# A change to a kernel

A Trainium2 kernel in Tile. Each change is traced through the code before it is run; then its result is given, and at the end why.

## The inputs

From the reference program:

~~~python
D_MODEL = 1024
BATCH = 1
SEQ = 256
DEPTH = 2
N_MIXERS = 2
N_ML_LAYERS = (DEPTH + 1) // 2
N_NSA_LAYERS = DEPTH // 2
RMS_EPS = 1e-6
LN_EPS = 1e-6
NEG_INF = -1e30
ML_INNER = 2 * D_MODEL
ML_HEADS = 4
ML_DH = ML_INNER // ML_HEADS
ML_CONV = 4
ML_QKV_BLK = 4
ML_NBLK = ML_INNER // ML_QKV_BLK
ML_CHUNK = 64
NSA_HEADS = 16
NSA_GROUPS = 4
NSA_HPG = NSA_HEADS // NSA_GROUPS
NSA_DK = 64
NSA_DV = 64
NSA_INNER = NSA_HEADS * NSA_DV
NSA_PROJ = NSA_HEADS * NSA_DK + 6 * NSA_GROUPS * NSA_DK + NSA_INNER + 3 * NSA_HEADS
ROPE_DIM = NSA_DK // 4
ROPE_THETA = 500000.0
CMP_BLOCK = 32
CMP_STRIDE = 16
CMP_HIDDEN = 2 * NSA_DK
SEL_BLOCK = 64
SEL_TOPK = 16
SEL_LOCAL = 2
SEL_FORCE = 1e9
SEL_Q_BLOCK = 16
WINDOW = 512
WIN_Q_BLOCK = 128
kernel_name = 'mlstm_nsa_interleaved_hybrid'
_drawn_inputs = setup_inputs
def setup_inputs(seed: int = 0) -> dict:
    key = jax.random.key(seed)
    ks = jax.random.split(key, 24)
    f32 = jnp.float32
    def nrm(k, shape, fan):
        return jax.random.normal(k, shape, f32) * fan ** -0.5
    def gain(k, shape):
        return 1.0 + 0.02 * jax.random.normal(k, shape, f32)
    def small(k, shape, s=0.02):
        return s * jax.random.normal(k, shape, f32)
    LM, LN = N_ML_LAYERS, N_NSA_LAYERS
    b_if = jnp.concatenate([small(ks[10], (LM, ML_HEADS), 0.1),
                            jnp.linspace(3.0, 6.0, ML_HEADS, dtype=f32)[None, :]
                            + small(ks[11], (LM, ML_HEADS), 0.01)], axis=-1)
    return {
        'x': jax.random.normal(ks[0], (BATCH, SEQ, D_MODEL), f32),
        'ml_norm': gain(ks[1], (LM, D_MODEL)),
        'ml_w_in': nrm(ks[2], (LM, D_MODEL, 2 * ML_INNER), D_MODEL),
        'ml_conv_w': nrm(ks[3], (LM, ML_CONV, ML_INNER), ML_CONV),
        'ml_conv_b': small(ks[4], (LM, ML_INNER)),
        'ml_w_q': nrm(ks[5], (LM, ML_NBLK, ML_QKV_BLK, ML_QKV_BLK), ML_QKV_BLK),
        'ml_w_k': nrm(ks[6], (LM, ML_NBLK, ML_QKV_BLK, ML_QKV_BLK), ML_QKV_BLK),
        'ml_w_v': nrm(ks[7], (LM, ML_NBLK, ML_QKV_BLK, ML_QKV_BLK), ML_QKV_BLK),
        'ml_w_if': nrm(ks[8], (LM, 3 * ML_INNER, 2 * ML_HEADS), 3 * ML_INNER),
        'ml_b_if': b_if,
        'ml_ln_w': gain(ks[12], (LM, ML_INNER)),
        'ml_skip': gain(ks[13], (LM, ML_INNER)),
        'ml_w_out': nrm(ks[14], (LM, ML_INNER, D_MODEL), ML_INNER),
        'nsa_norm': gain(ks[15], (LN, D_MODEL)),
        'nsa_w_in': nrm(ks[16], (LN, D_MODEL, NSA_PROJ), D_MODEL),
        'nsa_b_gate': small(ks[17], (LN, 3 * NSA_HEADS)),
        'nsa_cmp_pe': small(ks[18], (LN, 2, CMP_BLOCK, NSA_DK), 0.1),
        'nsa_cmp_w1': nrm(ks[19], (LN, 2, CMP_BLOCK * NSA_DK, CMP_HIDDEN), CMP_BLOCK * NSA_DK),
        'nsa_cmp_w2': nrm(ks[20], (LN, 2, CMP_HIDDEN, NSA_DK), CMP_HIDDEN),
        'nsa_w_out': nrm(ks[21], (LN, NSA_INNER, D_MODEL), NSA_INNER),
        'final_norm': gain(ks[22], (D_MODEL,)),
    }
def setup_inputs(seed=0):
    import zlib
    import numpy as np
    out = dict(_drawn_inputs(seed))
    spreads = {}
    factors = {'ml_conv_b': 3.558,
     'ml_ln_w': 5.882,
     'ml_skip': 8.0,
     'nsa_norm': 8.0,
     'nsa_b_gate': 22.888,
     'nsa_cmp_pe': 4.072,
     'final_norm': 8.0}
    for name, (base, spread) in spreads.items():
        noise = np.random.default_rng([zlib.crc32(name.encode()), seed]).standard_normal(out[name].shape)
        drawn = base * np.exp(spread * noise) if base else spread * noise
        out[name] = __import__('jax').numpy.asarray(drawn.astype(out[name].dtype))
    for name, factor in factors.items():
        out[name] = (out[name] * factor).astype(out[name].dtype)
    return out
~~~

## The kernel

This version passes the check below.

~~~python
from contextlib import ExitStack
import numpy as np
import concourse.bass as bass
import concourse.tile as tile
from concourse import mybir
from concourse._compat import with_exitstack
F32 = mybir.dt.float32
F32R = mybir.dt.float32r
AF = mybir.ActivationFunctionType
OP = mybir.AluOpType
AX = mybir.AxisListType
PSUM = bass.MemoryType.PSUM
P = 128
S = 256
D = 1024
KT = D // P
NH = 4
DH = 512
H2 = 16
G = 4
NEG = -1e30
F4 = 8
M2 = 6
SC = 6
LOOK = 2
PSB = {"ps": 2, "pt": 2, "px": 2, "acc0": 1, "acc1": 1}
WH = 4
WR = 4
PB = 5
PV = 5
KQ = 1
AHEAD = 3
ZT = 3
WARM = 8
ON_POOL = [(i, 1) for i in list(range(24)) + list(range(24, 48, 2))]
_C = {}
def _cols(table, items):
    o = 0
    for name, n in items:
        table[name] = (o, o + n)
        o += n
    return o
NC_C = _cols(_C, [
    ("bm", 32), ("selg", 64), ("maskt", P), ("mask2", 2 * P),
    ("ones", 2), ("cos", 16), ("sin", 16), ("cmask", 32), ("cany", 2), ("hmask", 4), ("oh", 512),
])
_A = {}
NC_A = _cols(_A, [
    ("wqk", 128), ("wv", 64), ("wkrep", 256), ("convw", 64), ("convb", 16), ("lnw", 16),
    ("skip", 16), ("bif", 2),
])
_B = {}
NC_B = _cols(_B, [("g", 8), ("pe", 32), ("w2k", P), ("w2v", 64), ("bg", 48)])
def constants():
    c = np.zeros((P, NC_C), np.float32)
    p = np.arange(P)
    def put(name, a):
        lo, hi = _C[name]
        c[:a.shape[0], lo:hi] = a.reshape(a.shape[0], hi - lo)
    put("bm", p[:, None] // 4 == np.arange(32)[None, :])
    selg = np.zeros((P, 2, 32))
    for j in range(4):
        for h in range(4):
            selg[32 * j + h, 0, h] = 1.0
            selg[32 * j + 4 + h, 1, h] = 1.0
    put("selg", selg)
    oh = np.zeros((64, 4, P))
    for h in range(4):
        oh[h, h] = oh[32 + h, h] = 1.0
    put("oh", oh)
    put("maskt", np.where(p[:, None] > p[None, :], NEG, 0.0))
    m = np.where(p[None, :] > p[:, None], NEG, 0.0)
    put("mask2", np.concatenate([0.0 * m, m], 1))
    put("ones", np.ones((P, 2)))
    pos = np.arange(S, dtype=np.float32)
    inv = np.float32(500000.0) ** (-np.arange(0, 16, 2, dtype=np.float32) / np.float32(16))
    ang = pos[:, None] * inv[None, :].astype(np.float32)
    tok = lambda a: a.reshape(2, P, -1).transpose(1, 0, 2)
    put("cos", tok(np.cos(ang)))
    put("sin", tok(np.sin(ang)))
    cc = np.arange(16)
    ok = (cc[None, :] * 16 + 31 <= np.arange(S)[:, None]) & (cc[None, :] < 15)
    put("cmask", tok(np.where(ok, 0.0, NEG)))
    put("cany", tok(ok.any(1, keepdims=True).astype(np.float32)))
    put("hmask", (p // 64 * 2 + p // 16 % 2)[:, None] == np.arange(4)[None, :])
    return c
def prep(x, ml_norm, ml_w_in, ml_conv_w, ml_conv_b, ml_w_q, ml_w_k, ml_w_v, ml_w_if, ml_b_if,
         ml_ln_w, ml_skip, ml_w_out, nsa_norm, nsa_w_in, nsa_b_gate, nsa_cmp_pe, nsa_cmp_w1,
         nsa_cmp_w2, nsa_w_out, final_norm):
    o = {}
    f = np.float32
    o["x"] = x[0]
    o["cst"] = constants()
    a = np.zeros((P, NC_A), f)
    def put(dst, tab, name, v):
        lo, hi = tab[name]
        dst[:v.shape[0], lo:hi] = v.reshape(v.shape[0], hi - lo)
    own = lambda w: w[0].reshape(16, 32, 4, 4).transpose(1, 3, 0, 2).reshape(P, 16, 4)
    put(a, _A, "wqk", np.concatenate([own(ml_w_q), own(ml_w_k)], 2))
    put(a, _A, "wv", own(ml_w_v))
    wk = ml_w_k[0].reshape(16, 32, 16).transpose(1, 0, 2)
    put(a, _A, "wkrep", np.repeat(wk[:, None], 4, 1).reshape(P, 256))
    chan = lambda v: v.reshape(-1, P).T
    put(a, _A, "convw", ml_conv_w[0].reshape(4, 16, P).transpose(2, 0, 1))
    put(a, _A, "convb", chan(ml_conv_b[0]))
    put(a, _A, "lnw", chan(ml_ln_w[0]))
    put(a, _A, "skip", chan(ml_skip[0]))
    o["pk0"] = np.concatenate([np.eye(P, dtype=f), chan(ml_norm[0])], 1)
    put(a, _A, "bif", ml_b_if[0].reshape(2, 4).T)
    o["pka"] = a
    wif = np.repeat(ml_w_if[0].reshape(3, 16, 32, 1, 4, 8), 4, 3).transpose(0, 2, 3, 1, 4, 5).reshape(3, P, 16, 4, 8)
    o["wif"] = np.concatenate([np.stack([wif[0], wif[1]], 2).reshape(P, 1024), wif[2].reshape(P, 512)], 1)
    o["wi1"] = ml_w_in[0].reshape(KT, P, 16, 256).transpose(2, 1, 0, 3).reshape(16 * P, 2048)
    o["wo1"] = ml_w_out[0].reshape(4, 4, P, 2, 512).transpose(3, 0, 2, 1, 4).reshape(8 * P, 2048)
    w = nsa_w_in[0]
    q, kc, vc, ks, vs, kw, vw, z, gl = np.split(w, np.cumsum([1024] + [256] * 6 + [1024]).tolist(), 1)
    def units(m):
        n = m.shape[1]
        return m.reshape(2, 4, P, n).transpose(0, 2, 1, 3).reshape(2 * P, 4 * n)
    cat = lambda *t: np.concatenate(t, 1)
    o["wi2"] = np.concatenate([units(cat(kc, vc)), units(cat(ks, kw)), units(q[:, :512]), units(q[:, 512:])], 0)
    o["wi2v"] = np.concatenate([units(cat(vs, gl[:, :24])), units(cat(vw, gl[:, 24:]))], 0)
    o["wi2z"] = z.reshape(KT, P, 4, 256).transpose(2, 1, 0, 3).reshape(4 * P, 2048)
    o["wo2"] = nsa_w_out[0].reshape(2, 4, P, 2, 512).transpose(3, 0, 2, 1, 4).reshape(4 * P, 2048)
    o["cw1"] = nsa_cmp_w1[0].reshape(2, 16, P, P).transpose(2, 0, 1, 3).reshape(P, 4096)
    b = np.zeros((P, NC_B), f)
    put(b, _B, "g", chan(nsa_norm[0]))
    put(b, _B, "pe", nsa_cmp_pe[0].reshape(2, 16, P).transpose(2, 0, 1))
    put(b, _B, "w2k", cat(nsa_cmp_w2[0, 0], nsa_cmp_w2[0, 0]))
    put(b, _B, "w2v", nsa_cmp_w2[0, 1])
    put(b, _B, "bg", np.repeat(nsa_b_gate[0][None], P, 0))
    o["pkb"] = b
    o["fng"] = np.repeat(final_norm[None], P, 0)
    return {k: np.ascontiguousarray(v) for k, v in o.items()}
@with_exitstack
def trunk(ctx, tc, a, out, dbg=None):
    nc = tc.nc
    dbg = dbg or {}
    sb = ctx.enter_context(tc.tile_pool(name="sb", bufs=1))
    layer = [ExitStack()]
    pool = [layer[0].enter_context(tc.tile_pool(name="s1", bufs=1))]
    pp = ctx.enter_context(tc.tile_pool(name="pp", bufs=1, space=PSUM))
    uid = [0]
    def tile_of(pl, shape, dt=F32, tag=None, bufs=1, name=None):
        uid[0] += 1
        n = f"{name or tag}_{uid[0]}"
        return pl.tile(shape, dt, tag=tag or n, bufs=bufs, name=n)
    def T(*x, **k):
        return tile_of(pool[0], *x, **k)
    def TS(*x, **k):
        return tile_of(sb, *x, **k)
    def PS(shape=(P, 512), tag="ps", name="ps"):
        uid[0] += 1
        return pp.tile(list(shape), F32, tag=tag, bufs=PSB[tag], name=f"{name}_{uid[0]}")
    f32 = lambda t: t.bitcast(F32)
    V, A, GP, PE = nc.vector, nc.scalar, nc.gpsimd, nc.tensor
    def split(hi, lo, src):
        A.activation(hi, src, AF.Copy)
        V.tensor_tensor(lo, src, f32(hi), op=OP.subtract)
    pk0 = TS([P, P + KT], name="pk0")
    nc.scalar.dma_start(pk0, a["pk0"])
    xt = [TS([P, 2, 512], name="x") for _ in range(2)]
    load_x = lambda n: nc.sync.dma_start(xt[n], a["x"][:, n * 512:(n + 1) * 512].rearrange("(t p) c -> p t c", p=P))
    load_x(0)
    x_cols = lambda tb, kt: xt[kt // 4][:, tb, (kt % 4) * P:(kt % 4 + 1) * P]
    n_res = _C["oh"][0]
    cst = TS([P, n_res], name="cst")
    pka = T([P, NC_A], name="pka")
    wifs = [T([P, 16, n // 128, 8], tag="f4", bufs=F4, name="wif") for n in (1024, 512)]
    pkb = TS([P, NC_B], name="pkb")
    C = lambda n: cst[:, _C[n][0]:_C[n][1]]
    CA = lambda n: pka[:, _A[n][0]:_A[n][1]]
    CB = lambda n: pkb[:, _B[n][0]:_B[n][1]]
    ident = pk0[:, 0:P]
    gain1 = pk0[:, P:]
    def load_unit(src, row, nk, nn):
        hk = nk // 2
        halves = []
        for i in range(2):
            raw = TS([P, hk, nn], tag="wr", bufs=WR)
            if (len(loaded), i) == (0, 1):
                load_x(1)
            nc.sync.dma_start(raw.rearrange("p k n -> p (k n)"), src[row * P:(row + 1) * P, i * hk * nn:(i + 1) * hk * nn])
            hi = TS([P, hk, nn], F32R, tag="wh", bufs=WH)
            lo = TS([P, hk, nn], F32R, tag="wl", bufs=WH)
            if (len(loaded), i) in ON_POOL:
                A.activation(hi, raw, AF.Copy)
                GP.tensor_tensor(lo, raw, f32(hi), op=OP.subtract)
            else:
                split(hi, lo, raw)
            halves.append((hi, lo))
        return halves
    plan = [(a["wi1"], i, KT, 256) for i in range(16)] + [(a["wo1"], i, 4, 512) for i in range(8)]
    plan += [(a["wi2"], i, 4, 512) for i in (2, 3, 4, 5)] + [(a["wi2v"], i, 4, 280) for i in range(4)]
    plan += [(a["wi2"], i, 4, 512) for i in (0, 1, 6, 7)] + [(a["wi2z"], i, KT, 256) for i in range(4)]
    plan += [(a["wo2"], i, 4, 512) for i in (0, 2, 1, 3)]
    loaded = []
    used = [0]
    def ahead(n):
        while len(loaded) < min(n, len(plan)):
            loaded.append(load_unit(*plan[len(loaded)]))
    def next_unit(src, row_, nn):
        i = used[0]
        used[0] += 1
        assert plan[i][0] is src and plan[i][1] == row_ and plan[i][3] == nn, (i, row_, nn)
        ahead(i + 1 + LOOK)
        return loaded[i]
    warm = TS([P, P], name="warm")
    GP.memset(warm, 0.0)
    idle = PS((P, P), tag="acc1")
    for _ in range(WARM):
        PE.matmul(idle, warm, warm, start=True, stop=True)
    mhalf = TS([P, 8], name="mhalf")
    GP.memset(mhalf, -0.5)
    def rstd_of(ms, n, name):
        k = ms.shape[1]
        me = T([P, k], name=name + "me")
        V.tensor_scalar(me, ms, 1.0 / n, 1e-6, op0=OP.mult, op1=OP.add)
        r = T([P, k], name=name)
        GP.tensor_tensor(r, me, mhalf[:, 0:k], op=OP.pow)
        return r
    ahead(2)
    nc.sync.dma_start(pka, a["pka"])
    nc.sync.dma_start(cst, a["cst"][:, 0:n_res])
    for t, o_, n in zip(wifs, (0, 1024), (1024, 512)):
        nc.sync.dma_start(t.rearrange("p a b c -> p (a b c)"), a["wif"][:, o_:o_ + n])
    def transposed_half(half, src, gain):
        kts = range(half * KT // 2, (half + 1) * KT // 2)
        pss = [PS((P, 2, S), tag=t) for t in ("ps", "pt")]
        at = lambda kt: pss[kt // 2 % 2][:, kt % 2, :]
        for tb in range(2):
            for kt in kts:
                PE.transpose(at(kt)[:, tb * P:(tb + 1) * P], src(tb, kt), ident)
        for kt in kts:
            A.activation(hh[:, kt, :], at(kt), AF.Copy, scale=gain[:, kt:kt + 1])
            V.scalar_tensor_tensor(hl[:, kt, :], at(kt), gain[:, kt:kt + 1], f32(hh[:, kt, :]),
                                   op0=OP.mult, op1=OP.subtract)
    def new_h():
        return [TS([P, KT, S], F32R, tag="hT", bufs=2) for _ in range(2)]
    hh, hl = new_h()
    for half in range(2):
        transposed_half(half, x_cols, gain1)
    def squares(ss, n, tb):
        junk = T([P, 512], tag="sq", bufs=1, name="junk")
        A.activation(junk, xt[n][:, tb, :], AF.Square, accum_out=ss[:, tb, n:n + 1])
    def token_scale(ss, name):
        ms = T([P, 2], name=name + "ms")
        V.tensor_reduce(ms, ss, axis=AX.X, op=OP.add)
        return rstd_of(ms, D, name)
    onesq = TS([P, P], name="onesq")
    GP.memset(onesq, 1.0)
    def token_rows(r, bank, **place):
        dg = T([P, 2, P], name="dg", **place)
        ps = PS((P, S), tag=bank)
        for tb in range(2):
            V.tensor_scalar(dg[:, tb, :], ident, r[:, tb:tb + 1], None, op0=OP.mult)
            PE.matmul(ps[:, tb * P:(tb + 1) * P], onesq, dg[:, tb, :], start=True, stop=True)
        return ps, dg
    ss1 = T([P, 2, 2], name="ss1")
    for n in range(2):
        for tb in range(2):
            squares(ss1, n, tb)
    r1 = token_scale(ss1, "r1")
    rb1 = T([P, S], name="rb1")
    V.tensor_copy(rb1, token_rows(r1, "acc1")[0])
    rb1h = T([P, S], name="rb1h")
    V.tensor_scalar(rb1h, rb1, 0.5, None, op0=OP.mult)
    spread = lambda r: r[:, None, :].to_broadcast([P, 2, S])
    bm = C("bm")[:, None, :, None].to_broadcast([P, 4, 32, 4])
    def blockdiag(src, dt, tag):
        t = T([P, 4, 32, 4], dt, tag="m2", bufs=M2)
        GP.tensor_tensor(t, src[:, :, None, :].to_broadcast([P, 4, 32, 4]), bm, op=OP.mult)
        return t.rearrange("p c n j -> p c (n j)")
    def project_channels(src, row, evac):
        halves = next_unit(src, row, 256)
        ps = PS((P, 2, S), tag="px")
        for k in range(KT):
            for c in range(2):
                hi, lo = halves[k // 4]
                wh, wl = hi[:, k % 4, c * P:(c + 1) * P], lo[:, k % 4, c * P:(c + 1) * P]
                mm = lambda l, r, **kw: PE.matmul(ps[:, c, :], l, r, skip_group_check=True, **kw)
                mm(wh, hh[:, k, :], start=k == 0 and c == 0, stop=False)
                mm(wh, hl[:, k, :], start=False, stop=False)
                mm(wl, hh[:, k, :], start=False, stop=k == KT - 1)
        evac(ps)
    gps = PS((P, S), tag="acc0")
    xcs, vs1, scs = [], [], []
    convw = CA("convw").rearrange("p (t c) -> p t c", t=4)
    for h in range(NH):
        xin = T([P, 4, S + 3], tag="xin", bufs=2)
        GP.memset(xin[:, :, 0:3], 0.0)
        for u in range(2):
            project_channels(a["wi1"], 2 * h + u,
                             lambda ps, u=u: V.tensor_tensor(xin[:, 2 * u:2 * u + 2, 3:], ps, spread(rb1), op=OP.mult))
        if h == 0:
            wqk = CA("wqk").rearrange("p (c i) -> p c i", c=16)
            wv = CA("wv").rearrange("p (c i) -> p c i", c=16)
            atmp = T([P, 16, 4, 4], tag="f4", bufs=F4, name="atmp")
            V.tensor_tensor(atmp, CA("wkrep").rearrange("p (c i j) -> p c i j", c=16, i=4),
                            wqk[:, :, 0:4, None].to_broadcast([P, 16, 4, 4]), op=OP.mult)
            AT = T([P, 16, 4], name="AT")
            V.tensor_reduce(AT, atmp.rearrange("p c i j -> p c j i"), axis=AX.X, op=OP.add)
            ATh = T([P, 16, 4], F32R, name="ATh")
            ATl = T([P, 16, 4], F32R, name="ATl")
            split(ATh, ATl, AT)
            weff = []
            for wgt, wif, nq in ((wqk, wifs[0], 2), (wv, wifs[1], 1)):
                tmp = T([P, 16, nq * 4, 8], tag="f4", bufs=F4, name="wtmp")
                V.tensor_tensor(tmp, wif, wgt[:, :, :, None].to_broadcast([P, 16, nq * 4, 8]), op=OP.mult)
                we = T([P, 16, 32], tag="m2", bufs=M2, name="weff")
                GP.memset(we, 0.0)
                V.tensor_reduce(we[:, :, 0:8], tmp.rearrange("p c i g -> p c g i"), axis=AX.X, op=OP.add)
                weff.append(we)
        bdh = blockdiag(ATh[:, 4 * h:4 * h + 4, :].bitcast(F32), F32R, "bdh")
        bdl = blockdiag(ATl[:, 4 * h:4 * h + 4, :].bitcast(F32), F32R, "bdl")
        bdv = blockdiag(wv[:, 4 * h:4 * h + 4, :], F32, "bdv")
        xc = T([P, 4, S], tag="f4", bufs=F4, name="xc")
        for c in range(4):
            ct = 4 * h + c
            V.tensor_scalar(xc[:, c, :], xin[:, c, 0:S], convw[:, 0, ct:ct + 1], CA("convb")[:, ct:ct + 1],
                            op0=OP.mult, op1=OP.add)
            for tap in range(1, 4):
                V.scalar_tensor_tensor(xc[:, c, :], xin[:, c, tap:tap + S], convw[:, tap, ct:ct + 1],
                                       xc[:, c, :], op0=OP.mult, op1=OP.add)
        A.activation(xc, xc, AF.Silu)
        xch = T([P, 4, S], F32R, tag="r4", bufs=8)
        xcl = T([P, 4, S], F32R, tag="r4", bufs=8)
        split(xch, xcl, xc)
        qh = T([P, 4, S], F32R, tag="r4", bufs=8)
        ql = T([P, 4, S], F32R, tag="r4", bufs=8)
        q32 = T([P, 4, P], tag="q32", bufs=1)
        for c2 in range(2):
            ps = PS((P, 2, S))
            for c in range(2):
                k = 2 * c2 + c
                PE.matmul(ps[:, c, :], bdh[:, k, :], xch[:, k, :], start=True, stop=False)
                PE.matmul(ps[:, c, :], bdh[:, k, :], xcl[:, k, :], start=False, stop=False)
                PE.matmul(ps[:, c, :], bdl[:, k, :], xch[:, k, :], start=False, stop=True)
            split(qh[:, 2 * c2:2 * c2 + 2, :], ql[:, 2 * c2:2 * c2 + 2, :], ps)
            A.activation(q32[:, 2 * c2:2 * c2 + 2, :], ps[:, :, P:S], AF.Copy)
        v = T([P, 2, DH], tag="f4", bufs=F4, name="v")
        for tb in range(2):
            ps = PS(tag="pt")
            for c in range(4):
                PE.matmul(ps[:, c * P:(c + 1) * P], xin[:, c, 3 + tb * P:3 + (tb + 1) * P], bdv[:, c, :],
                          start=True, stop=True)
            A.activation(v[:, tb, :], ps, AF.Copy)
        ps = PS()
        for c in range(4):
            for t, (l, r) in enumerate(((xch, qh), (xch, ql), (xcl, qh))):
                PE.matmul(ps[:, 0:S], l[:, c, 0:P], r[:, c, :], start=c == 0 and t == 0, stop=False,
                          skip_group_check=True)
            PE.matmul(ps[:, S:384], xc[:, c, P:S], q32[:, c, :], start=False, stop=c == 3, skip_group_check=True)
        sc = T([P, 384], tag="sc", bufs=SC)
        A.activation(sc, ps[:, 0:384], AF.Copy, scale=DH ** -0.5)
        for t, src in enumerate((xc, xin)):
            for c in range(4):
                rhs = src[:, c, :] if t == 0 else src[:, c, 3:]
                PE.matmul(gps[32 * c:32 * c + 32, :], weff[t][:, 4 * h + c, :], rhs,
                          start=h == 0 and t == 0, stop=h == NH - 1 and t == 1)
        xcs.append(xc)
        vs1.append(v)
        scs.append(sc)
    ident_r = TS([P, P], F32R, name="ident_r")
    V.tensor_copy(ident_r, ident)
    maskt_r = T([P, 2, P], F32R, name="maskt_r")
    V.tensor_copy(maskt_r, C("maskt")[:, None, :].to_broadcast([P, 2, P]))
    causal = C("mask2")
    graw = TS([P, S], name="graw")
    A.activation(graw, gps, AF.Copy)
    gr = PS((P, 2, S))
    selg = C("selg").rearrange("p (t m) -> p t m", t=2)
    for t in range(2):
        PE.matmul(gr[0:32, t, :], selg[:, t, :], graw, start=True, stop=True)
    rows = T([NH, 4, S], name="rows")
    gmn = T([64, 512], name="gmn")
    row = lambda i: rows[:, i, :]
    GP.memset(gmn, 0.0)
    gm, zrow = gmn[:, 0:S], gmn[0:NH, S:512]
    negm = T([64, 384], F32R, tag="sc", bufs=SC, name="negm")
    GP.memset(f32(negm), 0.0)
    bif = CA("bif")
    ip, fp = gr[0:NH, 0, :], gr[0:NH, 1, :]
    t1 = row(0)
    fb = row(2)
    V.tensor_scalar(fb, fp, bif[0:NH, 1:2], None, op0=OP.add)
    V.scalar_tensor_tensor(t1, fb, -1.0, fb, op0=OP.mult, op1=OP.min)
    A.activation(t1, t1, AF.Exp)
    A.activation(t1, t1, AF.Ln, bias=1.0)
    mn = row(1)
    V.tensor_scalar(mn, fb, 0.0, None, op0=OP.min)
    V.tensor_tensor(mn, mn, t1, op=OP.subtract)
    Fc = row(2)
    V.tensor_tensor_scan(Fc, mn, zrow, 0.0, OP.add, OP.add)
    V.scalar_tensor_tensor(gm[0:NH, :], ip, bif[0:NH, 0:1], Fc, op0=OP.add, op1=OP.subtract)
    Mr = row(3)
    V.tensor_tensor_scan(Mr, gm[0:NH, :], zrow, 0.0, OP.max, OP.max)
    A.activation(negm[0:NH, 0:S], Mr, AF.Copy, scale=-1.0)
    V.scalar_tensor_tensor(negm[32:32 + NH, 0:S], Mr, -1.0, f32(negm[0:NH, 0:S]), op0=OP.mult, op1=OP.subtract)
    for i in (0, 32):
        A.activation(negm[i:i + NH, S:384], f32(negm[i:i + NH, P:S]), AF.Copy)
    m_ = row(0)
    V.tensor_tensor(m_, Fc, Mr, op=OP.add)
    A.activation(gm[32:32 + NH, :], m_, AF.Exp, scale=-1.0)
    gcol = T([P, 2, 64], name="gcol")
    ps = PS((P, 2, 64))
    for tb in range(2):
        PE.transpose(ps[:, tb, :], gm[:, tb * P:(tb + 1) * P], ident[0:64, 0:64])
    V.tensor_copy(gcol, ps)
    oh_ = T([64, 4, P], tag="m2", bufs=M2, name="oh_")
    nc.scalar.dma_start(oh_.rearrange("p h m -> p (h m)"), a["cst"][0:64, n_res:])
    oh = T([64, 4, P], F32R, tag="m2", bufs=M2, name="oh")
    GP.tensor_copy(oh, oh_)
    hns = []
    for h in range(NH):
        wbd = PS()
        wb = wbd[:, 0:384]
        PE.matmul(wb, oh[:, h, :], negm, start=True, stop=False)
        PE.matmul(wbd.rearrange("p (a b) -> p a b", b=P)[:, 0:3:2, :], ident_r, maskt_r, start=False, stop=True)
        w = T([P, 384], tag="sc", bufs=SC)
        A.activation(w[:, 0:S], wb[:, 0:S], AF.Exp, bias=gcol[:, 0, h:h + 1])
        A.activation(w[:, S:384], wb[:, S:384], AF.Exp, bias=gcol[:, 1, h:h + 1])
        V.tensor_tensor(w, w, scs[h], op=OP.mult)
        den = wbd[:, 384:388].rearrange("p (t n) -> p t n", t=2)
        num = [PS(tag=t) for t in (("pt", "pt"), ("acc0", "acc1"))[h % 2]]
        for tb in range(2):
            blocks = ((0, w[:, 0:P]),) if tb == 0 else ((0, w[:, P:S]), (1, w[:, S:384]))
            for i, (jb, l) in enumerate(blocks):
                kw = dict(start=i == 0, stop=i == len(blocks) - 1)
                PE.matmul(den[:, tb, :], l, C("ones"), **kw)
            for i, (jb, l) in enumerate(blocks):
                kw = dict(start=i == 0, stop=i == len(blocks) - 1)
                PE.matmul(num[tb], l, vs1[h][:, jb, :], **kw)
        sm = lambda n, k=2: T([P, k], name=n, tag="sm" + n, bufs=2)
        r = sm("r")
        emn = gcol[:, :, 32 + h]
        V.scalar_tensor_tensor(r, den[:, :, 0], -1.0, emn, op0=OP.mult, op1=OP.max)
        V.tensor_tensor(r, den[:, :, 0], r, op=OP.max)
        V.reciprocal(r, r)
        mv = T([P, 2, 2], name="mv", tag="smmv", bufs=2)
        for tb in range(2):
            st = sm("st", 6)
            V.bn_stats(st, num[tb])
            V.bn_aggr(mv[:, tb, :], st)
        t = sm("t")
        V.tensor_tensor(t, r, r, op=OP.mult)
        V.tensor_tensor(t, t, mv[:, :, 1], op=OP.mult)
        V.tensor_scalar(t, t, 1e-6, None, op0=OP.add)
        GP.tensor_tensor(t, t, mhalf[:, 0:2], op=OP.pow)
        s = sm("s")
        V.tensor_tensor(s, r, t, op=OP.mult)
        nb = sm("nb")
        V.scalar_tensor_tensor(nb, mv[:, :, 0], -1.0, s, op0=OP.mult, op1=OP.mult)
        hn = T([P, 2, DH], tag="f4", bufs=F4, name="hn")
        for tb in range(2):
            A.activation(hn[:, tb, :], num[tb], AF.Identity, scale=s[:, tb:tb + 1], bias=nb[:, tb:tb + 1])
        hns.append(hn)
        GP.tensor_tensor(xcs[h], xcs[h], CA("skip")[:, 4 * h:4 * h + 4, None].to_broadcast([P, 4, S]), op=OP.mult)
    lnw = CA("lnw")
    ys = []
    for h in range(NH):
        z = T([P, 4, S], tag="zt", bufs=ZT, name="z")
        for u in range(2):
            def evac_z(ps, z=z[:, 2 * u:2 * u + 2, :]):
                V.tensor_tensor(z, ps, spread(rb1h), op=OP.mult)
                A.activation(ps, z, AF.Tanh)
                V.scalar_tensor_tensor(z, ps, 1.0, z, op0=OP.add, op1=OP.mult)
            project_channels(a["wi1"], 8 + 2 * h + u, evac_z)
        y = xcs[h]
        for c2 in range(2):
            ps = PS((P, 2, S))
            for c in range(2):
                for tb in range(2):
                    PE.transpose(ps[:, c, tb * P:(tb + 1) * P],
                                 hns[h][:, tb, (2 * c2 + c) * P:(2 * c2 + c + 1) * P], ident)
            for c in range(2):
                k = 2 * c2 + c
                V.scalar_tensor_tensor(y[:, k, :], ps[:, c, :], lnw[:, 4 * h + k:4 * h + k + 1], y[:, k, :],
                                       op0=OP.mult, op1=OP.add)
        V.tensor_tensor(y, y, z, op=OP.mult)
        yh = T([P, 4, S], F32R, tag="r4", bufs=8)
        yl = T([P, 4, S], F32R, tag="r4", bufs=8)
        split(yh, yl, y)
        ys.append((yh, yl))
    def out_project(src, nq, ys, each, order, tags, before=None, merged=False):
        accs, finish = {}, []
        for n, kq in order:
            if before:
                before(n, kq)
            if kq == 0:
                accs[n] = [[(slice(i * w, (i + 1) * w), PS((P, w), tag=t)) for i, t in enumerate(ts)]
                           for ts in tags[n] for w in (512 // len(ts),)]
            halves = next_unit(src, n * nq + kq, 512)
            yh, yl = ys[kq][:2]
            def block(tb, k, part, n=n, kq=kq, halves=halves, yh=yh, yl=yl):
                hi, lo = halves[k // 2]
                lh, ll = (t[:, k, tb * P:(tb + 1) * P] for t in (yh, yl))
                first, last = kq == 0 and k == 0, kq == nq - 1 and k == 3
                cols, acc = part
                three = [(lh, hi), (lh, lo), (ll, hi)]
                if last:
                    three = three[::-1]
                for i, (l, r) in enumerate(three):
                    PE.matmul(acc, l, r[:, k % 2, cols], start=first and i == 0, stop=last and i == 2)
            if kq < nq - 1:
                for k in range(4):
                    for tb in range(2):
                        for part in accs[n][tb]:
                            block(tb, k, part)
                continue
            if not merged:
                finish.clear()
            finish.append((n, block))
            if merged and len(finish) < 2:
                continue
            for tb in range(2):
                for n_, block_ in finish:
                    for k in range(2):
                        for part in accs[n_][tb]:
                            block_(tb, k, part)
                    for part in accs[n_][tb]:
                        for k in range(2, 4):
                            block_(tb, k, part)
                        cols, acc = part
                        V.tensor_tensor(xt[n_][:, tb, cols], acc, xt[n_][:, tb, cols], op=OP.add)
                        each(n_, tb, cols)
    ss2 = TS([P, 2, 2], name="ss2")
    def after_block(n, tb, cols):
        squares(ss2, n, tb)
    nc.sync.dma_start(pkb, a["pkb"])
    gain2 = CB("g")
    def before_unit(n, kq):
        nonlocal hh, hl
        if (n, kq) == (1, 1):
            hh, hl = new_h()
            transposed_half(0, x_cols, gain2)
    out_project(a["wo1"], 4, ys, after_block, [(n, kq) for n in range(2) for kq in range(4)],
                [(("acc0",), ("acc1",))] * 2, before_unit)
    if "x1" in dbg:
        for tb in range(2):
            for n in range(2):
                nc.sync.dma_start(dbg["x1"][tb * P:(tb + 1) * P, n * 512:(n + 1) * 512], xt[n][:, tb, :])
        return
    layer[0].close()
    pool[0] = ctx.enter_context(tc.tile_pool(name="s2", bufs=1))
    transposed_half(1, x_cols, gain2)
    r2 = token_scale(ss2, "r2")
    r8 = T([P, 2], name="r8")
    V.tensor_scalar(r8, r2, 0.125, None, op0=OP.mult)
    ps, dg = token_rows(r2, "acc0", tag="p0", bufs=PB)
    rb = T([P, S], tag="p0", bufs=PB, name="rb")
    V.tensor_copy(rb, ps)
    rbh = T([P, S], name="rbh")
    V.tensor_scalar(rbh, ps, 0.5, None, op0=OP.mult)
    rp = T([P, 2], name="rp")
    V.tensor_tensor(dg, rb.rearrange("p (s r) -> p r s", r=2), ident[:, None, :].to_broadcast([P, 2, P]), op=OP.mult)
    V.tensor_reduce(rp, dg, axis=AX.X, op=OP.add)
    def project_tokens(units, nn, tokens, evac, tags=("px", "px")):
        ps = [PS(tag=t) for t in tags]
        for i, (src, r_) in enumerate(units):
            halves = next_unit(src, r_, nn)
            for k in range(4):
                kt = 4 * i + k
                hi, lo = halves[k // 2]
                for t in range(2):
                    lh, ll = tokens(hh, kt, t), tokens(hl, kt, t)
                    o_ = ps[t][:, 0:nn]
                    PE.matmul(o_, lh, hi[:, k % 2, :], start=kt == 0, stop=False)
                    PE.matmul(o_, lh, lo[:, k % 2, :], start=False, stop=False)
                    PE.matmul(o_, ll, hi[:, k % 2, :], start=False, stop=kt == KT - 1)
        for t in range(2):
            evac(t, ps[t][:, 0:nn])
    blocks = lambda h_, kt, t: h_[:, kt, t * P:(t + 1) * P]
    parity = lambda h_, kt, t: h_[:, kt, :].rearrange("p (s r) -> p r s", r=2)[:, t, :]
    cosv = C("cos").rearrange("p (t f) -> p t f", t=2)
    sinv = C("sin").rearrange("p (t f) -> p t f", t=2)
    def rope(t, tb, out=None):
        n = 8
        cb = cosv[:, tb, None, :].to_broadcast([P, n, 8])
        sn = sinv[:, tb, None, :].to_broadcast([P, n, 8])
        u = T([P, 4, n, 8], tag="rope", bufs=1)
        t1, t2 = t[:, :, 0:8], t[:, :, 8:16]
        GP.tensor_tensor(u[:, 0], t1, cb, op=OP.mult)
        GP.tensor_tensor(u[:, 1], t2, sn, op=OP.mult)
        GP.tensor_tensor(u[:, 2], t2, cb, op=OP.mult)
        GP.tensor_tensor(u[:, 3], t1, sn, op=OP.mult)
        if out is None:
            GP.tensor_tensor(t1, u[:, 0], u[:, 1], op=OP.subtract)
            GP.tensor_tensor(t2, u[:, 2], u[:, 3], op=OP.add)
        else:
            d = lambda i: u[:, i, :, None, :].to_broadcast([P, n, 2, 8])
            GP.tensor_tensor(out[:, :, :, 0:8], d(0), d(1), op=OP.subtract)
            GP.tensor_tensor(out[:, :, :, 8:16], d(2), d(3), op=OP.add)
    ka = [T([P, 4, S], F32R, tag="ka", bufs=4, name="ka") for _ in range(2)]
    kb = [T([P, 4, S], F32R, tag="ka", bufs=4, name="kb") for _ in range(2)]
    def evac_k(tb, ps):
        kr = T([P, 8, 2, 64], tag="khl", bufs=2, name="kr")
        A.activation(kr, ps.rearrange("p (h d) -> p h d", h=8)[:, :, None, :].to_broadcast([P, 8, 2, 64]), AF.Copy,
                     scale=r2[:, tb:tb + 1])
        rope(kr[:, :, 0, :], tb, kr)
        for hc in range(2):
            pt = PS((P, 4, P), tag="pt")
            for j in range(4):
                g, br = 2 * hc + j // 2, j % 2
                PE.transpose(pt[:, j, :], kr[:, 4 * br + g, :, :].rearrange("p r d -> p (r d)"), ident)
            sl = slice(tb * P, (tb + 1) * P)
            split(ka[hc][:, :, sl], kb[hc][:, :, sl], pt)
    project_tokens([(a["wi2"], 2), (a["wi2"], 3)], 512, blocks, evac_k)
    qts, qus = [], []
    def queries(hc):
        qt = [T([P, 4, S], F32R, tag="qt", bufs=4, name="qt") for _ in range(2)]
        qu = T([P, 4, S], tag="qu", bufs=2, name="qu")
        def evac_q(tb, ps):
            qr = T([P, 8, 64], tag="kq", bufs=KQ, name="qr")
            A.activation(qr.rearrange("p h d -> p (h d)"), ps, AF.Copy, scale=r8[:, tb:tb + 1])
            pt = PS((P, 4, P), tag="pt")
            for m in range(4):
                PE.transpose(pt[:, m, :], qr[:, 2 * m:2 * m + 2, :].rearrange("p r d -> p (r d)"), ident)
            A.activation(qu[:, :, tb * P:(tb + 1) * P], pt, AF.Copy)
            rope(qr, tb)
            qs = T([P, 8, 2, 64], F32R, tag="khl", bufs=2, name="qs")
            A.activation(qs[:, :, 0, :], qr, AF.Copy)
            V.tensor_tensor(qs[:, :, 1, :], qr, f32(qs[:, :, 0, :]), op=OP.subtract)
            for g2 in range(2):
                pt = PS((P, 4, P), tag="pt").bitcast(F32R)
                for k in range(4):
                    PE.transpose(pt[:, k, :], qs[:, 4 * g2 + k, :, :].rearrange("p r d -> p (r d)"), ident_r)
                if g2 == 0:
                    A.activation(qt[g2][:, :, tb * P:(tb + 1) * P], pt, AF.Copy)
                else:
                    V.tensor_copy(qt[g2][:, :, tb * P:(tb + 1) * P], pt)
        project_tokens([(a["wi2"], 4 + 2 * hc), (a["wi2"], 5 + 2 * hc)], 512, blocks, evac_q, tags=(("acc0", "acc1"), ("px", "px"))[hc])
        qts.extend(qt)
        qus.append(qu)
    gt = T([P, 2, 48], name="gt")
    gv = gt.rearrange("p t (h k) -> p t h k", k=3)
    def scores(g, c2):
        pr = {}
        sums = T([P, 2, 2, 2], tag="sums", bufs=4)
        for kk in range(2):
            for tb in range(2):
                w_ = P * (tb + 1)
                ps = PS((P, 2, S))
                o_ = ps[:, :, 0:w_]
                lq = qts[g][:, 2 * c2 + kk, tb * P:(tb + 1) * P]
                ks_ = slice(2 * (g % 2), 2 * (g % 2) + 2)
                PE.matmul(o_, lq, ka[g // 2][:, ks_, 0:w_], start=True, stop=False)
                PE.matmul(o_, lq, kb[g // 2][:, ks_, 0:w_], start=False, stop=True)
                nm = T([P, 2], tag="nm", bufs=4)
                p_ = T([P, 2, w_], tag=f"p{tb}", bufs=PB, name="p_")
                for br in range(2):
                    V.tensor_tensor_reduce(p_[:, br, :], ps[:, br, 0:w_], causal[:, S - w_:S], scale=-1.0, scalar=3e38,
                                           op0=OP.add, op1=OP.min, accum_out=nm[:, br:br + 1])
                    A.activation(p_[:, br, :], p_[:, br, :], AF.Exp, scale=-1.0, bias=nm[:, br:br + 1],
                                 accum_out=sums[:, kk, tb, br:br + 1])
                pr[kk, tb] = p_
        return pr, sums
    def gated(g, c2, pr_sums):
        pr, sums = pr_sums
        V.reciprocal(sums, sums)
        for (kk, tb), p_ in pr.items():
            for br in range(2):
                GP.tensor_scalar(p_[:, br, :], p_[:, br, :], sums[:, kk, tb, br:br + 1],
                                 gv[:, tb, 4 * g + 2 * c2 + kk, br + 1:br + 2], op0=OP.mult, op1=OP.mult)
        return pr
    def values(g, pr):
        two = g == G - 1
        ogs = [PS((P, 1, S), tag=f"acc{c2}") for c2 in range(2)] if two else [PS((P, 2, S), tag="acc0")]
        def gate(og, n, o):
            y = T([P, n, S], tag="y", name="y")
            V.tensor_tensor(y, og, zs[g][:, o:o + n, :], op=OP.mult)
            o += 2 * (g % 2)
            split(ys2[g // 2][0][:, o:o + n, :], ys2[g // 2][1][:, o:o + n, :], y)
        def compressed_part(og, c2, stop):
            for i in range(2):
                PE.matmul(og, vbd[i][:, g, 2 * c2:2 * c2 + 2, :].rearrange("p r d -> p (r d)"),
                          pct[g // 2][:, g % 2, :, :].rearrange("p t c -> p (t c)"),
                          start=False, stop=stop and i == 1, skip_group_check=True)
        for c2 in range(2):
            og = ogs[c2][:, 0, :] if two else ogs[0][:, c2, :]
            pt0 = [T([P, 2, S], tag="pv", bufs=PV, name="pt0") for _ in range(2)]
            pt1 = T([P, 2, 2, P], tag="pv", bufs=PV, name="pt1")
            for br in range(2):
                pt = PS((P, 2, S), tag="pt")
                for kk in range(2):
                    for tb in range(2):
                        PE.transpose(pt[:, kk, tb * P:(tb + 1) * P], pr[c2][kk, tb][:, br, 0:P], ident)
                if br == 0:
                    A.activation(pt0[br], pt, AF.Copy)
                else:
                    V.tensor_copy(pt0[br], pt)
            pt = PS((P, 2, 2, P), tag="pt")
            for br in range(2):
                for kk in range(2):
                    PE.transpose(pt[:, br, kk, :], pr[c2][kk, 1][:, br, P:S], ident)
            A.activation(pt1, pt, AF.Copy)
            for br in range(2):
                for r in range(2):
                    PE.matmul(og[64 * r:64 * r + 64, :], vv[:, 0, br, g, :], pt0[br][:, r, :],
                              start=(two or c2 == 0) and br == 0, stop=False, skip_group_check=True)
            for br in range(2):
                for r in range(2):
                    PE.matmul(og[64 * r:64 * r + 64, P:S], vv[:, 1, br, g, :], pt1[:, br, r, :],
                              start=False, stop=False, skip_group_check=True)
            if two:
                compressed_part(og, c2, True)
                gate(ogs[c2], 1, c2)
        if not two:
            for c2 in range(2):
                compressed_part(ogs[0][:, c2, :], c2, c2 == 1)
            gate(ogs[0], 2, 0)
    def silu_z(g):
        z = T([P, 2, S], tag="z", bufs=4, name="z2")
        def evac(ps):
            V.tensor_tensor(z, ps, spread(rbh), op=OP.mult)
            A.activation(ps, z, AF.Tanh)
            V.scalar_tensor_tensor(z, ps, 1.0, z, op0=OP.add, op1=OP.mult)
        project_channels(a["wi2z"], g, evac)
        zs.append(z)
    zs, pct = [], []
    pairs = [(g, c2) for g in range(G) for c2 in range(2)]
    pr = {}
    queries(0)
    for pair in pairs[:AHEAD]:
        pr[pair] = scores(*pair)
    vv = T([P, 2, 2, G, 64], name="vv")
    gl = T([P, 2, 48], name="gl")
    for br in range(2):
        def evac_v(tb, ps, br=br):
            A.activation(vv[:, tb, br, :, :].rearrange("p g d -> p (g d)"), ps[:, 0:256], AF.Copy, scale=r2[:, tb:tb + 1])
            V.tensor_scalar(gl[:, tb, 24 * br:24 * br + 24], ps[:, 256:280], r2[:, tb:tb + 1], None, op0=OP.mult)
        project_tokens([(a["wi2v"], 2 * br), (a["wi2v"], 2 * br + 1)], 280, blocks, evac_v,
                       tags=(("px", "px"), ("acc0", "acc1"))[br])
    V.tensor_tensor(gt, gl, CB("bg")[:, None, :].to_broadcast([P, 2, 48]), op=OP.add)
    A.activation(gt, gt, AF.Exp, scale=-1.0)
    V.tensor_scalar(gt, gt, 1.0, None, op0=OP.add)
    V.reciprocal(gt, gt)
    for pair in pairs[:AHEAD]:
        pr[pair] = gated(*pair, pr[pair])
    cs = T([P, 2, G, 2, 64], tag="khl", bufs=2, name="cs")
    project_tokens([(a["wi2"], 0), (a["wi2"], 1)], 512, parity,
                   lambda t, ps: A.activation(cs[:, :, :, t, :], ps.rearrange("p (v g d) -> p v g d", v=2, g=G), AF.Copy,
                                              scale=rp[:, t:t + 1]))
    w1t = []
    for kv in range(2):
        for hf in range(2):
            t = T([P, 8, P], tag="wa", bufs=4, name="cw1")
            nc.scalar.dma_start(t.rearrange("p a b -> p (a b)"), a["cw1"][:, kv * 2048 + hf * 1024:kv * 2048 + (hf + 1) * 1024])
            w1t.append(t)
    pe_ = CB("pe").rearrange("p (v l) -> p v l", v=2)
    hps = PS((P, P), tag="acc1")
    for kv in range(2):
        ps = PS((P, G, P), tag="pt")
        for g in range(G):
            PE.transpose(ps[:, g, :], cs[:, kv, g, :, :].rearrange("p r d -> p (r d)"), ident)
        f = T([P, 16, G, 16], tag="cf", name="fl")
        GP.memset(f, 0.0)
        for g in range(G):
            src = ps[:, g, 0:128].rearrange("p (c l) -> p l c", l=8)
            for lh_ in range(2):
                V.tensor_tensor(f[:, 8 * lh_:8 * lh_ + 8, g, 0:15], src[:, :, lh_:lh_ + 15],
                                pe_[:, kv, 8 * lh_:8 * lh_ + 8, None].to_broadcast([P, 8, 15]), op=OP.add)
        for lp in range(16):
            PE.matmul(hps[64 * kv:64 * kv + 64, :], f[:, lp, :, :].rearrange("p g c -> p (g c)"),
                      w1t[2 * kv + lp // 8][:, lp % 8, :], start=lp == 0, stop=lp == 15)
    h1 = T([P, P], tag="t1", bufs=3, name="h1")
    V.tensor_copy(h1, hps)
    he = T([P, P], tag="t1", bufs=3, name="he")
    A.activation(he, hps, AF.Exp, scale=-1.0)
    V.tensor_scalar(he, he, 1.0, None, op0=OP.add)
    V.reciprocal(he, he)
    V.tensor_tensor(h1, h1, he, op=OP.mult)
    h1T = T([P, P], tag="t1", bufs=3, name="h1T")
    ps = PS((P, P), tag="acc1")
    PE.transpose(ps, h1, ident)
    V.tensor_copy(h1T, ps)
    kcb = T([P, G, 2, 16], name="kcb")
    GP.memset(kcb, 0.0)
    ps = PS((P, G, 16), tag="acc1")
    PE.matmul(ps.rearrange("p g c -> p (g c)"), CB("w2k"), h1T[:, 0:64], start=True, stop=True)
    for r in range(2):
        V.tensor_copy(kcb[64 * r:64 * r + 64, :, r, :], ps[64 * r:64 * r + 64, :, :])
    h1r = T([P, G, 8, 16], tag="cf", name="h1r")
    V.tensor_copy(h1r, h1T[:, 64:128].rearrange("p (g c) -> p g c", g=G)[:, :, None, :].to_broadcast([P, G, 8, 16]))
    ps = PS((P, G, 64), tag="acc1")
    for g in range(G):
        PE.matmul(ps[:, g, :], h1r[:, g, :, :].rearrange("p h c -> p (h c)"), CB("w2v"), start=True, stop=True)
    vc = [T([P, G, 64], F32R, name="vc") for _ in range(2)]
    split(*vc, ps)
    vbd = [T([P, G, 4, 64], F32R, name="vbd") for _ in range(2)]
    for b_, v_ in zip(vbd, vc):
        GP.tensor_tensor(b_, f32(v_)[:, :, None, :].to_broadcast([P, G, 4, 64]),
                         C("hmask")[:, None, :, None].to_broadcast([P, G, 4, 64]), op=OP.mult)
    cmv = C("cmask").rearrange("p (t c) -> p t c", t=2)
    gc = T([P, 2, H2], name="gc")
    V.tensor_tensor(gc, gv[:, :, :, 0], C("cany")[:, :, None].to_broadcast([P, 2, H2]), op=OP.mult)
    def compressed(hc):
        pct.append(T([P, 2, 2, P], F32R, name="pct"))
        ps = PS((P, S), tag="acc1")
        for m in range(4):
            PE.matmul(ps[32 * m:32 * m + 32, :], kcb[:, 2 * hc + m // 2, :, :].rearrange("p r c -> p (r c)"),
                      qus[hc][:, m, :], start=True, stop=True)
        st = T([P, S], tag="p0", bufs=PB, name="st")
        A.activation(st, ps, AF.Copy)
        ps = PS((P, 2, 8, 16), tag="acc1")
        for tb in range(2):
            PE.transpose(ps[:, tb, :, :].rearrange("p h c -> p (h c)"), st[:, tb * P:(tb + 1) * P], ident)
        sh = [P, 2, 8, 16]
        pc = T(sh, tag="pc")
        V.tensor_tensor(pc, ps, cmv[:, :, None, :].to_broadcast(sh), op=OP.add)
        mx = T([P, 2, 8], tag="pcm")
        bx = mx[:, :, :, None].to_broadcast(sh)
        V.tensor_reduce(mx, pc, axis=AX.X, op=OP.max)
        V.tensor_tensor(pc, pc, bx, op=OP.subtract)
        A.activation(pc, pc, AF.Exp)
        V.tensor_reduce(mx, pc, axis=AX.X, op=OP.add)
        V.reciprocal(mx, mx)
        V.tensor_tensor(mx, mx, gc[:, :, 8 * hc:8 * hc + 8], op=OP.mult)
        V.tensor_tensor(pc, pc, bx, op=OP.mult)
        ph = T([P, 8, 2, 32], F32R, tag="cf", name="ph")
        pairs_ = pc.rearrange("p t (m r) c -> p (t m) (r c)", r=2)
        A.activation(ph[:, :, 0, :], pairs_, AF.Copy)
        V.tensor_tensor(ph[:, :, 1, :], pairs_, f32(ph[:, :, 0, :]), op=OP.subtract)
        pt = PS((P, 2, 2, P), tag="acc1").bitcast(F32R)
        for tb in range(2):
            for m in range(2):
                PE.transpose(pt[:, m, tb, :], ph[:, 4 * tb + 2 * m:4 * tb + 2 * m + 2, :, :].rearrange("p m q c -> p (m q c)"), ident_r)
        A.activation(pct[hc], pt, AF.Copy)
    compressed(0)
    queries(1)
    ys2 = [[T([P, 4, S], F32R, tag="wa", bufs=4, name="y2") for _ in range(2)] for _ in range(2)]
    n_ = AHEAD
    for g in range(G):
        if g == 1:
            compressed(1)
        silu_z(g)
        while n_ < min(8, 2 * g + 2 + AHEAD):
            pr[pairs[n_]] = gated(*pairs[n_], scores(*pairs[n_]))
            n_ += 1
        values(g, [pr[g, 0], pr[g, 1]])
    fng = T([P, 2, 512], tag="khl", bufs=2, name="fng")
    nc.scalar.dma_start(fng.rearrange("p n c -> p (n c)"), a["fng"])
    ss3 = T([P, 2, 2], name="ss3")
    xg = [T([P, 512], tag="p1", bufs=PB, name="xg") for _ in range(2)]
    def after_block2(n, tb, cols):
        x_ = xt[n][:, tb, :]
        junk = PS(tag="pt", name="junk")
        A.activation(junk, x_, AF.Square, scale=1 / 32, accum_out=ss3[:, tb, n:n + 1])
        part = lambda i: ss3[:, tb, i:i + 1]
        if n == 0:
            V.tensor_scalar(part(0), part(0), 1e-6, None, op0=OP.add)
            if tb == 0:
                GP.tensor_tensor(xg[tb], x_, fng[:, n, :], op=OP.mult)
            return
        if tb == 1:
            V.tensor_tensor(xg[tb], xt[0][:, tb, :], fng[:, 0, :], op=OP.mult)
        r3 = T([P, 1], name=f"r3{tb}")
        GP.tensor_tensor(part(1), part(1), part(0), op=OP.add)
        GP.tensor_tensor(r3, part(1), mhalf[:, 0:1], op=OP.pow)
        rows_ = slice(tb * P, (tb + 1) * P)
        o_ = T([P, 512], tag="p1", bufs=PB, name="o")
        A.activation(o_, xg[tb], AF.Copy, scale=r3)
        nc.scalar.dma_start(out[rows_, 0:512], o_)
        o_ = T([P, 512], tag="p1", bufs=PB, name="o")
        V.scalar_tensor_tensor(o_, x_, r3, fng[:, 1, :], op0=OP.mult, op1=OP.mult)
        nc.sync.dma_start(out[rows_, 512:1024], o_)
    out_project(a["wo2"], 2, ys2, after_block2, [(0, 0), (1, 0), (0, 1), (1, 1)], [(("px",), ("px",)), (("ps",), ("ps",))], merged=True)
_OUT = ((S, D), "float32")
def kernel(**inputs):
    import concourse.bacc as _bacc
    import concourse.tile as _tile
    from concourse import mybir as _mybir
    from concourse.bass_utils import run_bass_kernel_spmd as _run
    arrays = prep(**{k: np.asarray(v) for k, v in inputs.items()})
    nc = _bacc.Bacc("TRN2", target_bir_lowering=False, num_devices=1)
    args = {}
    feed = {}
    for name, v in arrays.items():
        feed[f"in_{name}_dram"] = v
        args[name] = nc.dram_tensor(f"in_{name}_dram", v.shape, _mybir.dt.from_np(v.dtype), kind="ExternalInput").ap()
    out = nc.dram_tensor("out_0_dram", _OUT[0], _mybir.dt.from_np(np.dtype(_OUT[1])), kind="ExternalOutput").ap()
    with _tile.TileContext(nc, schedule_with_timeline_sim=True) as tc:
        trunk(tc, args, out)
    r = _run(nc, [feed], core_ids=[0])
    return np.asarray(r.results[0]["out_0_dram"]).reshape(1, S, D)
~~~

## The check

Each version is built for the chip and then run in the instruction-level simulator with its race detector on. The run must end, and the outputs must be finite and agree with the reference within bounds. A version can fail by a data race, a semaphore race, a deadlock, NaN or inf, wrong values, a read of memory that it has not written, or a refusal by the build. The simulator fills memory that was never written with NaN and refuses most reads of bytes that still belong to an earlier tile. Tile gives a tile its slot at its first write; tiles of one tag take their slots in the order in which the code first writes them, while other ready work may be reordered; a deadlock over slots is found when the kernel is built.

## Change 1, to the kernel above

~~~diff
--- before.py
+++ after.py
@@ -20,19 +20,26 @@
 G = 4
 NEG = -1e30
 F4 = 8
-M2 = 6
-SC = 6
+M2 = 7
+VA = 2
+V_POOL = (0, 2)
+SC = 8
 LOOK = 2
 PSB = {"ps": 2, "pt": 2, "px": 2, "acc0": 1, "acc1": 1}
 WH = 4
 WR = 4
 PB = 5
-PV = 5
-KQ = 1
-AHEAD = 3
+PV = 4
+KQ = 2
+AHEAD = 2
+MORE = 4
+CG = 1
+ZF = 1
 ZT = 3
 WARM = 8
-ON_POOL = [(i, 1) for i in list(range(24)) + list(range(24, 48, 2))]
+NOT_POOL = (11,)
+BOTH = (14, 15, 16, 17)
+ON_POOL = [(i, 1) for i in list(range(24)) + list(range(24, 48, 2)) if i not in NOT_POOL] + [(i, 0) for i in BOTH]
 _C = {}
 def _cols(table, items):
     o = 0
@@ -366,13 +373,20 @@
     maskt_r = T([P, 2, P], F32R, name="maskt_r")
     V.tensor_copy(maskt_r, C("maskt")[:, None, :].to_broadcast([P, 2, P]))
     causal = C("mask2")
+    vsps = []
+    def split_v(h):
+        vsps.append([T([P, 2, DH], F32R, tag="r4", bufs=8, name="vsp") for _ in range(2)])
+        A.activation(vsps[h][0], vs1[h], AF.Copy)
+        (GP if h in V_POOL else V).tensor_tensor(vsps[h][1], vs1[h], f32(vsps[h][0]), op=OP.subtract)
+    for h in range(VA):
+        split_v(h)
     graw = TS([P, S], name="graw")
     A.activation(graw, gps, AF.Copy)
     gr = PS((P, 2, S))
     selg = C("selg").rearrange("p (t m) -> p t m", t=2)
     for t in range(2):
         PE.matmul(gr[0:32, t, :], selg[:, t, :], graw, start=True, stop=True)
-    rows = T([NH, 4, S], name="rows")
+    rows = T([NH, 4, S], tag="f4", bufs=F4, name="rows")
     gmn = T([64, 512], name="gmn")
     row = lambda i: rows[:, i, :]
     GP.memset(gmn, 0.0)
@@ -413,6 +427,9 @@
     GP.tensor_copy(oh, oh_)
     hns = []
     for h in range(NH):
+        if h >= VA:
+            split_v(h)
+        vsp = vsps[h]
         wbd = PS()
         wb = wbd[:, 0:384]
         PE.matmul(wb, oh[:, h, :], negm, start=True, stop=False)
@@ -421,16 +438,19 @@
         A.activation(w[:, 0:S], wb[:, 0:S], AF.Exp, bias=gcol[:, 0, h:h + 1])
         A.activation(w[:, S:384], wb[:, S:384], AF.Exp, bias=gcol[:, 1, h:h + 1])
         V.tensor_tensor(w, w, scs[h], op=OP.mult)
+        ws = [T([P, 384], F32R, tag="sc", bufs=SC) for _ in range(2)]
+        split(*ws, w)
+        w2 = T([P, P], tag="w2", bufs=2, name="w2")
+        V.tensor_tensor(w2, w[:, P:S], w[:, S:384], op=OP.add)
         den = wbd[:, 384:388].rearrange("p (t n) -> p t n", t=2)
         num = [PS(tag=t) for t in (("pt", "pt"), ("acc0", "acc1"))[h % 2]]
         for tb in range(2):
-            blocks = ((0, w[:, 0:P]),) if tb == 0 else ((0, w[:, P:S]), (1, w[:, S:384]))
-            for i, (jb, l) in enumerate(blocks):
-                kw = dict(start=i == 0, stop=i == len(blocks) - 1)
-                PE.matmul(den[:, tb, :], l, C("ones"), **kw)
-            for i, (jb, l) in enumerate(blocks):
-                kw = dict(start=i == 0, stop=i == len(blocks) - 1)
-                PE.matmul(num[tb], l, vs1[h][:, jb, :], **kw)
+            blocks = ((0, 0),) if tb == 0 else ((0, P), (1, S))
+            PE.matmul(den[:, tb, :], w2 if tb else w[:, 0:P], C("ones"), start=True, stop=True)
+            three = [(jb, o, i, j) for jb, o in blocks for i, j in ((0, 0), (0, 1), (1, 0))]
+            for t in three:
+                jb, o, i, j = t
+                PE.matmul(num[tb], ws[i][:, o:o + P], vsp[j][:, jb, :], start=t == three[0], stop=t == three[-1])
         sm = lambda n, k=2: T([P, k], name=n, tag="sm" + n, bufs=2)
         r = sm("r")
         emn = gcol[:, :, 32 + h]
@@ -831,12 +851,15 @@
     ys2 = [[T([P, 4, S], F32R, tag="wa", bufs=4, name="y2") for _ in range(2)] for _ in range(2)]
     n_ = AHEAD
     for g in range(G):
-        if g == 1:
+        if g == CG:
             compressed(1)
-        silu_z(g)
-        while n_ < min(8, 2 * g + 2 + AHEAD):
+        if ZF:
+            silu_z(g)
+        while n_ < min(8, 2 * g + 2 + MORE):
             pr[pairs[n_]] = gated(*pairs[n_], scores(*pairs[n_]))
             n_ += 1
+        if not ZF:
+            silu_z(g)
         values(g, [pr[g, 0], pr[g, 1]])
     fng = T([P, 2, 512], tag="khl", bufs=2, name="fng")
     nc.scalar.dma_start(fng.rearrange("p n c -> p (n c)"), a["fng"])
~~~

### Trace

1. The hunks in order.
 - Constants: tag `m2` goes 6 to 7 slots, `sc` 6 to 8, `pv` 5 to 4, `kq` 1 to 2. `AHEAD` goes 3 to 2, and `MORE = 4`, `CG = 1`, `ZF = 1`, `VA`, `V_POOL` are new. `ON_POOL` loses (11,1) and gains (14..17, 0).
 - Before `graw`: `split_v` writes `vsp` hi/lo tiles (tag `r4`, [P,2,512] F32R) for heads 0 and 1. `rows` moves to tag `f4`.
 - mLSTM loop: `split_v(h)` runs for h=2,3. `ws` adds two `sc` tiles, `w2` is a new tag, `den` becomes one matmul per tb, and `num` becomes F32R triples.
 - NSA loop: the bound uses `MORE`, and the position of `silu_z` is chosen by `ZF`.

2. `ON_POOL`. Is `GP.tensor_tensor(lo, raw, f32(hi), ...)` legal for the extra halves? All three operands are SBUF tiles of one shape, as in the halves already on Pool, and the Trainium skill's GPSIMD page bars PSUM. `hi` is written by the `A.activation` just before. Unit 11's second half goes through `split`, which computes the same value on Vector. Closed.

3. `r4`, 8 slots. Each head writes xch, xcl, qh, ql, so heads 2 and 3 hold all eight. `vsp` 0 and 1 (four tiles) take head 2's slots, freed after its score matmuls; `vsp` 2 and 3 take head 3's. Then yh/yl of head 0 need `vsp` 0 back, which is released by head 0's `num` matmuls. None of those matmuls needs a y tile, so no cycle arises. Sizes match at 1024 floats.

4. `f4`, 8 slots. After the first loop xc0..3 and v0..3 hold all eight. Does `rows` have a slot? `vs1[h]` is now read only by `split_v`. v0 and v1 are split before `rows` is first written (`V.tensor_scalar(fb, ...)`), so two slots come free. `rows` takes one. Its last read is `A.activation(gm[32:32 + NH, :], m_, ...)`, ahead of the loop's dependence on `gcol`.
 - hn0 and hn1 use the other freed slot and that of `rows`.
 - v2 is freed by `split_v(2)` for hn2, and v3 by `split_v(3)` for hn3.
 - xc tiles stay live throughout, and need no replacement.
 The slots close exactly. `rows` is [4,4,256], or 4096 bytes per partition, equal to the slot. Each row is still written before it is read: row 2, row 0, row 1, row 3.

5. `sc`, 8 slots. In head 0, sc0..3, `negm`, w, ws[0], ws[1] make eight. In head 1, w takes the slot of sc0, released by `V.tensor_tensor(w, w, scs[h], ...)`. ws[0] can take sc1's, and ws[1] takes w0 or a head 0 `ws` after the `den`/`num` matmuls. Those use `pt` in head 0 and `acc0`/`acc1` in head 1; `acc0` was released by the `graw` copy. In head 3 only `negm` and earlier `ws` remain, so it is looser. `w2` is double buffered and read only by its `den` matmul.

6. `den` arithmetic. Previously tb=1 summed `w[:, P:S]` and `w[:, S:384]` over partitions by two accumulating matmuls. Now `w2` is their elementwise sum, followed by one matmul against `ones`; the total is the same. tb=0 keeps `w[:, 0:P]`. `start=True` on each clears the written-bits of the whole bank, but the Trainium skill's PSUM page says data survive and only bits are cleared. The `wb` group is finished and no group in that bank is left open. Both `den` results stand.

7. `num` arithmetic. For tb=0, `three` is (0,0,0,0), (0,0,0,1), (0,0,1,0). For tb=1 it is six tuples, with o=128 against jb=0 and o=256 against jb=1; `o:o+P` ends at 384, inside `ws`. All tuples are distinct, so exactly one start and one stop fire. `num[tb]` has its own 2 KiB bank. hi·hi + hi·lo + lo·hi is the form used elsewhere for F32R, with only lo·lo dropped, so error stays near fp32 size. Both operands are F32R tiles written by A.activation and a subtract into F32R output. Every column of `ws` and `vsp` is written before use. The two inputs of the `w2` add lie in one tile from partition 0, so they share a quadrant.

8. Layer 1 space. Change: `sc` +3072, `m2` +2048, `w2` +1024, `rows` −4096, net +2048. Total of pool `sb`: 544 + 8192 + 2208 + 1120 + 49152 (wr, wh, wl) + 512 + 32 + 16384 + 512 + 512 + 1024 + 16 = 80208. Pool `s1`: pka 2248, f4 32768, sq 2048, small 40, dg/rb1/rb1h 3072, m2 14336, xin 8288, AT tiles 768, r4 32768, q32 2048, sc 12288, maskt_r 1024, gmn 2048, gcol 512, w2 1024, sm 144, zt 12288 = 127712. The sum is 207920 against about 208 KiB; rounding small tiles to 32 bytes adds about 400. It fits. Layer 2: `pv` −2048 and `kq` +2048 cancel.

9. `p0`/`p1`, 5 slots each. Each pair takes two of each. `AHEAD = 2` puts pairs 0 and 1 in four slots; `st` of `compressed(0)` takes the fifth `p0`. In g=0 the `while` bound is min(8, 6), so pairs 2..5 are written before `values(0)` in code. Pair 2's second tile must wait. For what? For the transposes of pair 0 in `values(0)`, which need pair 0, `pt` banks and `pv`, none of them held by the blocked scores (these hold only `ps`, `nm`, `sums`). Tile may run that ready work first, so it drains.
 - g=1: `st` of `compressed(1)` follows pairs 4 and 5 in tag order, and these wait for pairs 2 and 3 to be freed by `values(1)`. `values(1)` uses `pct[g // 2]`, which is `pct[0]`, and bank `acc0`, while `compressed(1)` uses `acc1`. No dependence runs back.
 - g=1 also queues pairs 6 and 7 behind that `st`; they need pairs 4 and 5 freed by transposes in `values(2)`, which read only `pr`. `values(2)` then needs `pct[1]`, available once `st` had its slot.
 - g=3: `values(3)` uses `acc1` after `compressed(1)` in tag order, and n_ is already 8.

10. `PV = 4`. One c2 takes three tiles; the next c2's first takes the fourth. Its second waits for the c2=0 value matmuls into `og`. Those need `acc0`, released by `evac_v` for g=0 and by the previous `gate` after that, with z from `silu_z` through `px`. No matmul of c2=0 waits on a c2=1 tile: for g<3 only `compressed_part` comes after both, and it reads no `pv` tile. `pt` has two banks and each is emptied into `pv` in order. This does not close on itself.

11. Remaining. `ZF = 1` and `CG = 1` leave the order as it was. `KQ = 2` only loosens `qr`. `M2 = 7` holds weff twice, bdh, bdl, bdv and two more. `n_ = AHEAD` matches `pairs[:AHEAD]`, so every pair is scored and gated once. `vsps[h]` is appended in head order before each index.

12. No fault was found. The riskiest new access is `rows` in the full `f4` tag, together with pairs 2..5 queued on five slots. The first is closed by `split_v` being the last reader of v0 and v1 ahead of `rows`; the second by the transposes in `values` depending only on already gated tiles. The forecast is a pass, with slot deadlock the residual risk.

Verdict before the run: it passes the check (chance of passing: 86 in 100).

### Result

The version passed the check.

## Why change 1 passed

A near version deadlocked:

~~~text
DeadlockException: Deadlock detected!
Tile sc_193_1137 (needed by I-1139, InstTensorTensor from kernel.py::163) is waiting for a slot of tag 'sc' of pool 's1' (bufs=6); all of that tag's slots are held by negm_183_1099, sc_114_631, sc_145_852, sc_176_1073, sc_191_1132, sc_192_1136.
Tile ps_238_1288 (needed by I-1289, InstMatmult from kernel.py::428) is waiting for a slot of tag 'ps' of pool 'pp' (bufs=2); all of that tag's slots are held by ps_206_1182, ps_222_1235.
Tile z_309_1781 (needed by I-1843, InstTensorTensor from kernel.py::477) is waiting for a slot of tag 'zt' of pool 's1' (bufs=3); all of that tag's slots are held by z_252_1337, z_271_1485, z_290_1633.
[cut]
~~~

From that version to this one (the hunks that bear on the fault; 8 others are left out):

~~~diff
--- before.py
+++ after.py
@@ -21,6 +21,8 @@
 NEG = -1e30
 F4 = 8
-M2 = 6
-SC = 6
+M2 = 7
+VA = 2
+V_POOL = (0, 2)
+SC = 8
 LOOK = 2
 PSB = {"ps": 2, "pt": 2, "px": 2, "acc0": 1, "acc1": 1}
~~~

The tightest place is tag `sc` in head 0. Before its lo tile, the code writes sc0..3, `negm`, `w` and the hi tile of `ws`. `split` reads `w` and hi to write lo, so neither can be freed first. Every head's `wb` matmul reads `negm`, and sc1..3 are released only by later heads' `V.tensor_tensor(w, w, scs[h], op=OP.mult)`, whose `w` comes after lo in tag order. Only sc0 can be freed in time.

The rule, from the task's account of Tile and the message: a tile of a tag waits until a slot is released, in first-write order.

The near version has `SC = 6`. Its message names lo (`sc_193`, an InstTensorTensor) waiting, with all six slots held by `negm_183`, `sc_114`, `sc_145`, `sc_176` (sc1..3), `sc_191` (`w`) and `sc_192` (hi). The sixth slot, sc0's, had gone to hi. The `ps` and `z` lines are likely consequences: `"ps": 2` and `ZT = 3` are unchanged in the passing version.

`SC = 8` holds sc0..3, `negm`, `w`, hi and lo together. Seven would also cover head 0, by reusing sc0 (not run). Head 1 then takes sc0's slot for `w` and sc1's or a head 0 tile's slot for the next two.

On a chip. No chip run of this version is shown, and a pass in the simulator leaves that open.

The trace in hindsight. The forecast was right. Step 5 decided it: "sc0..3, `negm`, w, ws[0], ws[1] make eight" is exactly what the near version lacked.
Step 5 is false in "In head 3 only `negm` and earlier `ws` remain": sc3 is also live until head 3's own multiply. Step 9 is false in "these hold only `ps`, `nm`, `sums`": with four slots taken by pairs 0 and 1, pair 2 also holds a fifth `p0` and a fifth `p1`. Step 5's "Those use `pt` in head 0 and `acc0`/`acc1` in head 1" holds for `num` only: `den` lies in `wbd`, tag `ps`. None of these changes a verdict.
The space sum of step 8 recounts to 80208 + 127712 = 207920. The pass settles the slot doubts left on `f4`, `p0`/`p1` and `pv`. Step 12 ranked `rows` and the pairs above `sc`, where the near version broke.

To carry over. When a change adds tiles to a tag, count at the first trip every tile that only work behind the new tile (by data or in tag order) can release, plus the new tile and the operands of the instruction that writes it, and compare that with `bufs`.
